# A change to a kernel

A Trainium2 kernel in Tile. Each change is traced through the code before it is run; then its result is given, and at the end why.

## The inputs

From the reference program:

~~~python
D_MODEL = 1024
BATCH = 1
SEQ = 1024
DEPTH = 1
PLE_DIM = 256
NORM_EPS = 1e-6
S5_WIDTH = 512
S5_GROUP = 16
S5_GROUPS = S5_WIDTH // S5_GROUP
S5_STATE = 64
S5_DT_MIN = 1e-3
S5_DT_MAX = 1e-1
LRU_WIDTH = 1280
LRU_HEADS = 10
LRU_HEAD_DIM = LRU_WIDTH // LRU_HEADS
LRU_C = 8.0
CONV_WIDTH = 4
IN_SPLITS = (
    S5_WIDTH,
    2 * S5_WIDTH,
    2 * S5_WIDTH + LRU_WIDTH,
    2 * S5_WIDTH + 2 * LRU_WIDTH,
    2 * S5_WIDTH + 2 * LRU_WIDTH + D_MODEL,
)
IN_COLS = 2 * S5_WIDTH + 2 * LRU_WIDTH + 2 * D_MODEL
kernel_name = 'hybrid_s5_rglru_gated_parallel'
~~~

The reference program's inputs, by name, type and shape:

~~~text
x: float32 [1, 1024, 1024]
p: float32 [1, 1, 1024, 256]
g_pre: float32 [1, 1024]
w_in: float32 [1, 1024, 5632]
s5_a_re: float32 [1, 32, 64]
s5_a_im: float32 [1, 32, 64]
s5_log_dt: float32 [1, 32]
s5_b_re: float32 [1, 32, 64, 16]
s5_b_im: float32 [1, 32, 64, 16]
s5_c_re: float32 [1, 32, 16, 64]
s5_c_im: float32 [1, 32, 16, 64]
s5_d: float32 [1, 512]
w_glu: float32 [1, 512, 1024]
w_bs: float32 [1, 512, 1024]
conv_w: float32 [1, 4, 1280]
conv_b: float32 [1, 1280]
lru_w_a: float32 [1, 10, 128, 128]
lru_b_a: float32 [1, 1280]
lru_w_x: float32 [1, 10, 128, 128]
lru_b_x: float32 [1, 1280]
lru_lambda: float32 [1, 1280]
w_bl: float32 [1, 1280, 1024]
w_out: float32 [1, 1024, 1024]
g_post: float32 [1, 1024]
w_ple: float32 [1, 256, 1024]
w_ple_gate: float32 [1, 1024, 1024]
~~~

## The kernel

This version passes the check below. Parts that the changes do not touch are left out, as marked.

~~~python
import math
from contextlib import ExitStack
import concourse.bass as bass
import concourse.tile as tile
from concourse import mybir
from concourse._compat import with_exitstack
from concourse.masks import make_identity
F32 = mybir.dt.float32
F32R = mybir.dt.float32r
I32 = mybir.dt.int32
AF = mybir.ActivationFunctionType
ALU = mybir.AluOpType
PSUM = bass.MemoryType.PSUM
DRAM = bass.MemoryType.DRAM
P = 128
NT = 1024
HT = 512
ND = 8
NS = 4
NL = 10
EPS = 1e-6
MAGIC = 12582912.0
# ... lines 23 to 25 left out
TWO_PI = (6.28125, 0.0019340515136718750, 1.2552365660667419e-06, -4.6957524e-10)
CPAR = (("g_pre", 8), ("g_post", 8), ("lam", 10), ("b_a", 10), ("b_x", 10), ("conv_b", 10), ("conv_w", 40))
SPAR = (("a_re", 48), ("a_im", 48), ("log_dt", 48), ("d_skip", 32), ("b", 1024), ("c", 1024))
F_ROWS = (0, 1, 4, 2, 5, 3, 6, 7)
def weight_plan():
    blocks, quads = [], []
    def chunk(names):
        first = len(blocks)
        blocks.extend(names)
        return (first, len(names))
    def cut(c):
        for o in range(0, c[1], 4):
            quads.append(("plain", c, o, min(4, c[1] - o)))
    def col(name, m, ks):
        return [(name, k, m) for k in ks]
    def plain(names):
        for o in range(0, len(names), 8):
            cut(chunk(names[o:o + 8]))
    for m in range(0, ND, 2):
        plain(col("w_ple", m, range(2)) + col("w_ple", m + 1, range(2)))
    lo, hi = range(4), range(4, ND)
    plain(col("w_in", 0, lo) + col("w_in", 1, lo))
    plain(col("w_in", 2, lo) + col("w_in", 0, hi))
    plain(col("w_in", 1, hi) + col("w_in", 2, hi))
    plain(col("w_in", 3, range(ND)))
    for m in (*range(36, 44), *range(28, 36), 4, 5):
        plain(col("w_in", m, range(ND)))
    def gated(m, head):
        c = chunk(col("w_in", m, range(ND)))
        quads.append(("plain", c, 0, 4))
        if head >= 0:
            plain([("w_a", head, 0), ("w_x", head, 0)])
        quads.append(("plain", c, 4, 4))
    for m in range(NL):
        gated(8 + m, m - 1)
        plain(col("w_in", 18 + m, range(ND)))
    gated(6, NL - 1)
    plain(col("w_in", 7, range(ND)))
    hi2 = range(8, NL)
    for ks in (lo, hi2, hi):
        if ks is hi2:
            plain([b for m in range(0, ND, 2) for b in col("w_bl", m, hi2)])
            continue
        for m in (0, 4):
            plain(col("w_bl", m, ks) + col("w_bl", m + 2, ks))
    for j in range(NS):
        plain(col("w_glu", 4 + j, range(NS)) + col("w_glu", j, range(NS)))
    for m in range(0, ND, 2):
        c0, c1 = (chunk(col("w_bl", m + i, range(8))) for i in range(2))
        for part in ("O2", "S1", "P", "S3", "S4", "A22"):
            if part == "P":
                plain(col("w_bl", m, hi2) + col("w_bl", m + 1, hi2))
            else:
                quads.append((part, c0, c1, 4))
    for n in range(0, ND, 2):
        plain([b for d in F_ROWS[n:n + 2] for b in col("w_bs", d, range(NS))])
    def outs(m, ks):
        cut(chunk(col("w_out", m, ks) + col("w_out", m + 2, ks)))
    for m, ks in ((0, lo), (4, lo), (0, hi)):
        outs(m, ks)
    for m in range(0, ND, 2):
        c0, c1 = (chunk(col("w_out", m + i, range(ND))) for i in range(2))
        quads.extend((part, c0, c1, 4) for part in ("O2", "S3", "S1", "O4" if m else "S4"))
    for m, ks in ((1, hi), (5, hi), (4, hi)):
        outs(m, ks)
    cs = [chunk(col("w_ple_gate", m, range(ND))) for m in range(ND)]
    for h in range(2):
        if not h:
            for ks in (lo, hi):
                cut(chunk(col("w_ple_gate", 0, ks) + col("w_ple_gate", 1, ks)))
        for c in cs[0 if h else 2:]:
            cut(c)
    return blocks, quads
BLOCKS, QUADS = weight_plan()
FIRST = ("O2",)
def chunk_users():
    last, begun = {}, {}
    for i, q in enumerate(QUADS):
        for c in q[1:2] if q[0] == "plain" else q[1:3]:
            if q[0] in FIRST or q[0] == "plain" and q[2] == 0:
                begun[c] = i
            last[begun[c], c] = i
    return last
LAST = chunk_users()
class Weights:
    RING = 6
    RAW = 4
    BY_DMA = ("w_bs", "w_out", "w_ple_gate")
    def __init__(self, ctx, tc, src):
        self.nc = tc.nc
        self.src = src
        self.rawp = ctx.enter_context(tc.tile_pool(name="wraw", bufs=self.RAW))
        self.tmp = ctx.enter_context(tc.tile_pool(name="wtmp", bufs=1))
        self.ring = ctx.enter_context(tc.tile_pool(name="wring", bufs=self.RING))
# ... lines 120 to 128 left out
    def load(self, c):
        if c[1] == 2:
            t = self.tmp.tile([P, 2 * P], F32, tag="rawg", name=f"wraw{self.loads}")
        else:
            t = self.rawp.tile([P, 8 * P], F32, tag="raw", name=f"wraw{self.loads}")
        self.loads += 1
        self.nc.sync.dma_start(t[:, :c[1] * P], self.src[:, c[0] * P:(c[0] + c[1]) * P])
        return t
    def fetch(self, upto):
        while self.fetched <= min(upto, len(QUADS) - 1):
            q = QUADS[self.fetched]
            need = 2 if q[0] in FIRST else 1 if q[0] == "plain" and q[2] == 0 else 0
            small = need == 1 and q[1][1] == 2
            live = self.live[small] = [i for i in self.live[small] if i >= len(self.done) - len(self.owed)]
            if need + len(live) > (1 if small else self.RAW):
                return
            for c in q[1:1 + need]:
                live.append(LAST[self.fetched, c])
                self.raws[c] = self.load(c)
            self.fetched += 1
    def sum(self, upto):
        G = self.nc.gpsimd
        while len(self.ready) <= min(upto, len(QUADS) - 1):
            i = len(self.ready)
            self.fetch(i)
            q = QUADS[i]
            s = self.sums
            if q[0] == "O2" and len(self.done) < i:
                return
            def add(name, a, b, op, into=None):
                if into is None:
                    s[name] = self.tmp.tile([P, HT], F32, tag=name, name=f"w{name}_{i}")
                else:
                    s[name] = s[into]
                G.tensor_tensor(s[name], s[a], s[b], op)
            if q[0] == "plain":
                _, c, o, n = q
                self.ready.append((self.raws[c][:, o * P:(o + n) * P], n))
                continue
            if q[0] in FIRST:
                r0, r1 = (self.raws[c] for c in q[1:3])
                s.update(A11=r0[:, :HT], A12=r0[:, HT:], A21=r1[:, :HT], A22=r1[:, HT:])
            if q[0] == "O2":
                self.lows(i)
                add("S1", "A21", "A22", ALU.add)
                add("S2", "S1", "A11", ALU.subtract)
            if q[0] in ("S4", "O4"):
                add("S4", "A12", "S2", ALU.subtract, "S2")
            if q[0] == "S3":
                add("S3", "A11", "A21", ALU.subtract, "A21")
            self.ready.append((s[q[0].replace("O", "S")], 4))
    def make(self, upto):
        nc = self.nc
        while len(self.done) <= min(upto, len(QUADS) - 1):
            i = len(self.done)
            self.sum(i)
            src, n = self.ready[i]
            t = self.ring.tile([P, 2, 4, P], F32R, tag="q", name=f"wq{i}")
            hi = t[:, 0].rearrange("p b m -> p (b m)")[:, :n * P]
            lo = t[:, 1].rearrange("p b m -> p (b m)")[:, :n * P]
            nc.scalar.activation(hi, src, AF.Copy)
            q = QUADS[i]
            if q[0] == "plain" and BLOCKS[q[1][0]][0] in self.BY_DMA and i < len(QUADS) - 2 * ND:
                nc.scalar.activation(lo, src, AF.Copy, scale=-1.0)
                nc.gpsimd.dma_start(lo.bitcast(F32), src, accum_op=ALU.add)
            else:
                self.owed.append((i, lo, src, hi))
            self.done.append(t)
    def lows(self, upto):
        while self.owed and self.owed[0][0] <= upto:
            _, lo, src, hi = self.owed.pop(0)
            self.nc.vector.tensor_tensor(lo, src, hi.bitcast(F32), ALU.subtract)
    def next(self):
        self.make(self.pos)
        self.lows(self.pos)
        t = self.done[self.pos]
        n = QUADS[self.pos][3]
        self.pos += 1
        return [(t[:, 0, b, :], t[:, 1, b, :]) for b in range(n)]
    def ahead(self, held=1):
        n = self.pos + self.RING - 1 - held
        self.make(n)
        self.lows(n - 1)
        self.fetch(n + 8)
        self.sum(n + 2)
# ... lines 214 to 224 left out
):
    nc = tc.nc
    V, S, G, T = nc.vector, nc.scalar, nc.gpsimd, nc.tensor
    const = ctx.enter_context(tc.tile_pool(name="const", bufs=1))
    dram = ctx.enter_context(tc.tile_pool(name="dram", bufs=1, space=DRAM))
    px = ctx.enter_context(tc.tile_pool(name="px", bufs=2, space=PSUM))
    wide_ctx = ExitStack()
    pw2 = wide_ctx.enter_context(tc.tile_pool(name="pw2", bufs=3, space=PSUM))
    W = Weights(ctx, tc, w)
    pages = ctx.enter_context(tc.tile_pool(name="pages", bufs=1))
    page_pool = {i: pages for i in range(14)}
    def page(i, name, dt=F32R):
        return page_pool[i].tile([P, 2 * NT], dt, tag=f"pg{i}", name=name)
    ple_d = dram.tile([ND, P, NT], F32, name="ple_d")
    sgl_d = dram.tile([ND, P, NT], F32, name="sgl_d")
    sgs_d = dram.tile([ND, P, NT], F32, name="sgs_d")
    sil_d = dram.tile([NS, P, NT], F32, name="sil_d")
    ms_d = dram.tile([ND, P, NT], F32, name="ms_d")
    u_d = dram.tile([NS, 8, 16, 8, P], F32, name="u_d")
    y_d = dram.tile([NS, 8, 8, 16, P], F32, name="y_d")
    pt_d = dram.tile([2, 8, 32 * P], F32, name="pt_d")
    def cst(shape, name, value=None, dt=F32):
        t = const.tile(shape, dt, name=name)
        if value is not None:
            V.memset(t, value)
        return t
# ... lines 251 to 265 left out
    HALF = [slice(0, HT), slice(HT, NT)]
    def split(hi, lo, src, eng=None):
        S.activation(hi, src, AF.Copy)
        (eng or V).tensor_tensor(lo, src, hi.bitcast(F32), ALU.subtract)
    def three(ps, wb, xb, start, stop, more=False, xl_last=False):
        (wh, wl), (xh, xl) = wb, xb
        T.matmul(ps, wh, xh, start=start, stop=False, skip_group_check=more)
        for a, b in ((wl, xh), (wh, xl)) if xl_last else ((wh, xl), (wl, xh)):
            T.matmul(ps, a, b, start=False, stop=stop and a is (wh if xl_last else wl), skip_group_check=more)
    def wide(name):
        return pw2.tile([P, NT], F32, tag="pw2", name=name)
    def bank(name):
        return pp.tile([P, HT], F32, tag="pp", name=name)
    bg = []
    def tick():
        for g in list(bg):
            if next(g, bg) is bg:
                bg.remove(g)
    def drain():
        while bg:
            tick()
    def plain(nk, rhs, name, halves=(0, 1), wblocks=None):
        ps = {h: bank(f"ps_{name}_{h}") for h in halves}
        k = 0
        while k < nk:
            if wblocks is None:
                W.ahead()
            for wb in (wblocks or W.next()):
                for h in halves:
                    three(ps[h], wb, rhs(k, h), k == 0, k == nk - 1)
                k += 1
            if wblocks is None:
                tick()
        return ps
    def two(nk, rhs, name, pre=lambda k: None, ps=None):
# ... lines 301 to 315 left out
        return ps
    def rows(rhs, name, nk=ND, between=lambda q: False):
        ps = wide(f"ps_{name}")
        k, held = 0, 1
# ... lines 320 to 329 left out
    def tok_rstd(v, ssqs, n, name, res, diag):
        nch = n // P
        ps = px.tile([P, HT], F32, tag="px", name=f"pst_{name}")
# ... lines 333 to 349 left out
        for h in range(n // HT):
            pb = px.tile([P, HT], F32, tag="px", name=f"psb_{name}_{h}")
# ... lines 352 to 354 left out
        yield
    def pexp(take, src, n):
        x0, kf, q, e, m1 = (take(n) for _ in range(5))
        si = take(n).bitcast(I32)
# ... lines 359 to 386 left out
    def weave(*gens):
        gens = list(gens)
        while gens:
            for g in list(gens):
                if next(g, weave) is weave:
                    gens.remove(g)
            yield
    def quarter(t):
        return t.rearrange("p (k n) -> p k n", n=HT)
    tc.swap_default_side()
    edge = ctx.enter_context(tc.tile_pool(name="edge", bufs=1))
    edge.tile([P, 120], F32, name="edge")
    s5x = ExitStack()
    sk = s5x.enter_context(tc.tile_pool(name="sk", bufs=1))
    pctx = ExitStack()
    prob = pctx.enter_context(tc.tile_pool(name="prob", bufs=1))
    pro = pctx.enter_context(tc.tile_pool(name="pro", bufs=1))
    x_half = [pool.tile([P, 4, NT], F32, name=f"xt{i}") for i, pool in enumerate((pro, prob))]
    def xt(k, s=slice(0, NT)):
        return x_half[k // 4][:, k % 4, s]
    def two_rows(i, name, dt=F32):
        return page(i, name, dt).rearrange("p (k n) -> p k n", k=2)
# ... lines 409 to 414 left out
    NPAR = sum(n for _, n in SPAR)
    NPT = NPAR - 2048
    pt = scratch[:, :NPT]
    braw = page(7, "braw", F32)
    ET = mybir.EngineType
    ctx.enter_context(tc.manual_schedule(engines={ET.PE, ET.DVE, ET.Activation, ET.Pool}))
    sgn = sk.tile([P, 1], F32, name="sgn")
    bb = sk.tile([P, 512], F32, name="bb")
    d_skip = sk.tile([16, 32], F32, name="d_skip")
    r8 = sk.tile([P, 16], F32, name="r8")
    sinp = sk.tile([P, 160], F32, name="sinp")
    cosp = sk.tile([P, 160], F32, name="cosp")
    pw = sk.tile([P, 2, 9, 32], F32, name="pw")
    toep = sk.tile([P, 4, P], F32, name="toep")
    tq = sk.tile([P, 4, 32], F32, name="tq")
# ... lines 430 to 432 left out
    warm = px.tile([P, HT], F32, tag="px", name="warm")
    for _ in range(8):
        T.matmul(warm[:, :P], ones, ones, start=True, stop=True)
    def load_x(ks):
        for k in ks:
            nc.sync.dma_start(xt(k), x[k * P:(k + 1) * P, :])
# ... lines 439 to 451 left out
    def weights(upto):
        W.make(upto)
        W.lows(upto)
# ... lines 455 to 462 left out
    def g32(t):
        return t.rearrange("p (g c) -> p g c", g=32)
    pw_r, pw_i = pw[:, 0], pw[:, 1]
    bb_1 = g32(bb)
    def s5_params():
        used = [NPT]
        def take(n):
            used[0] += n
            assert used[0] <= 2 * NT
            return scratch[:, used[0] - n:used[0]]
# ... lines 473 to 480 left out
        ex1, _ = yield from pexp(take, ex_in, 58)
# ... lines 482 to 507 left out
        def magnitude():
            mg_in = take(48)
            V.tensor_tensor(mg_in, pv["a_re"], dt, ALU.mult)
            yield
            V.tensor_scalar(mg_in[:, 32:48], mg_in[:, 32:48], 8.0, None, ALU.mult)
            yield
            ex2.extend((yield from pexp(take, mg_in, 48)))
# ... lines 515 to 530 left out
        S.activation(sn, ph, AF.Sin, scale=0.5)
        S.activation(cs, ph, AF.Sin, scale=-0.5, bias=halfpi)
# ... lines 533 to 574 left out
        G.tensor_tensor(zi, zi, den, ALU.mult)
        def wide(t, sign):
            if sign:
                s_ = take(32)
                G.tensor_tensor(s_, t, sgn.to_broadcast([P, 32]), ALU.mult)
                t = s_
            return t.unsqueeze(2).to_broadcast([P, 32, 16])
# ... lines 582 to 586 left out
        def powers_zoh():
            V.tensor_tensor(pz[:, 0], rv, z_r, ALU.mult)
            V.tensor_tensor(pt_[:, 0], iv, z_i, ALU.mult)
            V.tensor_tensor(pz[:, 0], pz[:, 0], pt_[:, 0], ALU.subtract)
            V.tensor_tensor(pz[:, 1], rv, z_i, ALU.mult)
            V.tensor_tensor(pt_[:, 1], iv, z_r, ALU.mult)
            V.tensor_tensor(pz[:, 1], pz[:, 1], pt_[:, 1], ALU.add)
            V.tensor_tensor(pz[:, 1], pz[:, 1], sgn.unsqueeze(2).to_broadcast([P, 8, 32]), ALU.mult)
# ... lines 595 to 601 left out
    turned = []
    def turn():
        pzt = turned[1]
        ps = px.tile([P, HT], F32, tag="px", name="pwT")
        for n in range(4):
            T.transpose(ps[:, n * P:(n + 1) * P], pzt[:, n * P:(n + 1) * P], ident)
        pzs = pzt[:, 1024:1536]
        S.activation(pzs, ps, AF.Copy)
        nc.sync.dma_start(pt_d.rearrange("r (h q) (g n) -> (q g) (r h) n", h=2, n=P),
                          pzs.rearrange("p (m n) -> p m n", n=P))
    prep = s5_params()
    def prep_all(n):
        for i, _ in enumerate(prep):
            if i % n == n - 1:
                yield
    adds = []
    def square(k):
        sq = sqs[k % 2][:, k // 2 % 2] if k else ssq
        if k in (1, 3):
            (V if k == 1 else G).tensor_tensor(sq, xt(k), xt(k), ALU.mult)
        else:
            S.activation(sq, xt(k), AF.Square)
        if k:
            adds.append(sq)
    def add_squares(left):
        while len(adds) > left:
            V.tensor_tensor(ssq, ssq, adds.pop(0), ALU.add)
    rb = []
    ssqs = [ssq]
    stats = tok_rstd(pro.tile([P, 4 * ND], F32, name="rs_pre"), ssqs, NT, "pre", rb, sdp[:, 1])
    hq = {}
    def hplain(k, h):
        hi, lo = hq[f"B{1 + k // 4}{1 + h}"]
        return hi[:, k % 4, :], lo[:, k % 4, :]
    def h_hi(k):
        for h in range(2):
            xs = xt(k, HALF[h])
            V.scalar_tensor_tensor(xs, xs, gpre[:, k:k + 1], rb[h], ALU.mult, ALU.mult)
            S.activation(hplain(k, h)[0], xs, AF.Copy)
    def h_lo(k):
        for h in range(2):
            hi, lo = hplain(k, h)
            (G if h and k else V).tensor_tensor(lo, xt(k, HALF[h]), hi.bitcast(F32), ALU.subtract)
    def h_pages(names):
        for n, i0 in names:
            hq[n] = [quarter(page(i0 + j, f"h{n}{j}")) for j in range(2)]
    rows_ps = []
    def evict(m):
        sb = ple_sb[m // 2][:, m % 2]
        S.activation(sb, rows_ps[m], AF.Copy)
        nc.sync.dma_start(ple_d[m], sb)
    A, E, Q = square, evict, weights
    plan = {0: ((A, 0), (A, 1)),
# ... lines 655 to 661 left out
    for m in range(ND):
        if m % 2 == 0:
            wb = W.next()
        ps = wide(f"ps_ple{m}")
        rows_ps.append(ps)
        for k in range(2):
# ... lines 668 to 690 left out
    def u_half(m, h, ps, up):
        up = up.rearrange("p (j k) -> p j k", j=8)
        S.activation(up.rearrange("p j k -> p k j"), ps.rearrange("p (k j) -> p k j", j=8), AF.Copy)
        nc.sync.dma_start(u_d[m].rearrange("g c j k -> (g c) j k")[:, :, 64 * h:64 * h + 64], up)
# ... lines 695 to 697 left out
    def u_col(t, k, wb):
        for h in range(2):
            three(us[t][:, HALF[h]], wb[k % 4], hplain(k, h), k == 0, k == ND - 1)
# ... lines 701 to 716 left out
    for t in range(3):
        wb = W.next()
# ... lines 719 to 723 left out
        for h in range(2):
            up = ups[:, 2 * t + h, :] if t < 2 else pro.tile([P, HT], F32, tag=f"up{h}", name=f"up{h}")
            u_half(t, h, us[t][:, HALF[h]], up)
    pctx.close()
    ev = s5x.enter_context(tc.tile_pool(name="ev", bufs=2))
    wk = s5x.enter_context(tc.tile_pool(name="wk", bufs=1))
    cc = wk.tile([P, 2, 512], F32, tag="cc", name="cc")
# ... lines 731 to 735 left out
    e_tab = {}
    def s5_ladders():
        t = page(6, "etab", F32)
        e1 = t[:, :512].rearrange("p (r i n) -> p r i n", r=2, i=16)
        e2 = t[:, 512:768].rearrange("p (r i n) -> p r i n", r=2, i=16)
        tm = t[:, 768:1024].rearrange("p (r i n) -> p r i n", r=2, i=16)
        e_tab[1], e_tab[2] = e1, e2
        for e, m0, steps in ((e1, 1, 4), (e2, 5, 3)):
            V.memset(e[:, 0, :, 0:1], 1.0)
            V.memset(e[:, 1, :, 0:1], 0.0)
            for m in range(steps):
                n = 1 << m
                er, ei = (v[:, m0 + m, :].unsqueeze(1).unsqueeze(3).to_broadcast([P, 2, 16, n]) for v in (cosv, sinv))
                src, dst, t_ = e[:, :, :, 0:n], e[:, :, :, n:2 * n], tm[:, :, :, :n]
                V.tensor_tensor(dst, src, er, ALU.mult)
                V.tensor_tensor(t_, src, ei, ALU.mult)
                V.tensor_tensor(dst[:, 0], dst[:, 0], t_[:, 1], ALU.subtract)
                V.tensor_tensor(dst[:, 1], dst[:, 1], t_[:, 0], ALU.add)
                if m % 2:
                    yield
    def s5_table(hb):
        tt = wk.tile([P, 2, 2, P], F32, tag="tt", name=f"tt{hb}", bufs=2)
        s5["tt", hb] = tt
        sb = wk.tile([P, 2, 2, P], F32, tag="sb", name=f"sb{hb}")
        for i in range(2):
            e1 = e_tab[1][:, :, 2 * hb + i].unsqueeze(2).to_broadcast([P, 2, 8, 16])
            e2 = e_tab[2][:, :, 2 * hb + i]
            for r, t in ((0, tt), (1, sb)):
                V.tensor_tensor(t[:, :, i].rearrange("p r (a b) -> p r a b", b=16),
                                e2[:, r].unsqueeze(1).unsqueeze(3).to_broadcast([P, 2, 8, 16]), e1, ALU.mult)
            yield
        V.tensor_tensor(tt[:, 0], tt[:, 0], sb[:, 1], ALU.subtract)
        V.tensor_tensor(tt[:, 1], tt[:, 1], sb[:, 0], ALU.add)
        yield
    wload = {}
    def s5_load(hb):
        if hb > 7:
            return
        t = page(2 + hb % 2, f"wn{hb}", F32).rearrange("p (s r n) -> p s r n", s=2, r=2)
        for r in range(2):
            nc.sync.dma_start(t[:, 0, r],
                              pt_d[r, :, HT * hb:HT * hb + HT].unsqueeze(0).to_broadcast([16, 8, HT]))
        nc.sync.dma_start(
            t[:, 1].rearrange("p r n -> p (r n)"),
            sbt[:, NT * hb:NT * hb + NT].unsqueeze(1).to_broadcast([16, 8, NT]))
        U = wk.tile([P, 4, P], F32, tag="U", name=f"U{hb}", bufs=2)
        nc.sync.dma_start(U, u_d[hb // 2][4 * (hb % 2):4 * (hb % 2) + 4].rearrange("g c j k -> (c j) g k"))
        wload[hb] = t, U
    def powers(t, hb, sl):
        return t[:, sl, 4 * hb:4 * hb + 4].rearrange("p d g -> p g d").unsqueeze(3)
    def s5_out_weights(hb):
        if hb == 0:
            G.tensor_tensor(cc[:, 0], cc[:, 0], sgn.to_broadcast([P, 512]), ALU.mult)
        ca = wk.tile([P, 4, 9, 16], F32, tag="ca", name=f"ca{hb}", bufs=2)
        s5["ca", hb] = ca
        t9 = wk.tile([P, 576], F32, tag="kt", name=f"t9_{hb}").rearrange("p (g d c) -> p g d c", g=4, d=9)
        pr, pi = (powers(t, hb, slice(0, 9)).to_broadcast([P, 4, 9, 16]) for t in (pw_r, pw_i))
        c1, c2 = (t[:, 4 * hb:4 * hb + 4, :].unsqueeze(2).to_broadcast([P, 4, 9, 16]) for t in (c_1, c_2))
        G.tensor_tensor(ca, pr, c1, ALU.mult)
        G.tensor_tensor(t9, pi, c2, ALU.mult)
        G.tensor_tensor(ca, ca, t9, ALU.subtract)
    def s5_main(hb, table, before):
        b, i0, g0 = hb // 2, 2 * hb, 4 * (hb % 2)
        ta = wk.tile([P, 2, 2, P], F32, tag="ta", name=f"ta{hb}")
        tb = wk.tile([P, 2, 2, P], F32, tag="tb", name=f"tb{hb}")
        tt = s5["tt", hb]
        ca = s5["ca", hb]
        wn, U = wload.pop(hb)
        V.tensor_tensor(wn[:, 0], wn[:, 0], wn[:, 1], ALU.mult)
        win = wn[:, 0, 0].rearrange("p (g n) -> p g n", g=4)
        V.tensor_tensor(wn[:, 0, 0], wn[:, 0, 0], wn[:, 0, 1], ALU.subtract)
        dd = wk.tile([16, 4, 16], F32, tag="dd", name=f"dd{hb}")
        G.tensor_tensor(
            dd, ident[:16, :16].unsqueeze(1).to_broadcast([16, 4, 16]),
            d_skip[:, 4 * hb:4 * hb + 4].unsqueeze(2).to_broadcast([16, 4, 16]), ALU.mult)
        yield
        before()
        s5_load(hb + 1)
        yield
        kt = wk.tile([P, 576], F32, tag="kt", name=f"kt{hb}")[:16, :HT].rearrange("p (g m) -> p g m", g=4)
        ps = px.tile([P, HT], F32, tag="px", name=f"pkt{hb}")
        for g in range(4):
            T.matmul(ps[32 * g:32 * g + 16, :P], bb_1[:, 4 * hb + g, :],
                     ca[:, g, 0:8, :].rearrange("p d c -> p (d c)"), start=True, stop=True, tile_position=(0, 32 * g))
        for g in range(4):
            S.activation(kt[:, g, :], ps[32 * g:32 * g + 16, :P], AF.Copy)
        V.tensor_tensor(kt[:, :, 0:16], kt[:, :, 0:16], dd, ALU.add)
        for j in range(8):
            nc.sync.dma_start(toep[j::8, :, 16 * j:P], kt[:, :, 0:P - 16 * j])
        yield
        pin = px.tile([P, 2, 2, P], F32, tag="px", name=f"pin{hb}")
        for g in range(4):
            T.matmul(pin[:, g // 2, g % 2, :], win[:, g, :], U[:, g, :], start=True, stop=True)
        next(table, None)
        yield
        pq = wk.tile([P, 4, P], F32, tag="pq", name=f"pq{hb}").rearrange("p (r i) n -> p r i n", r=2)
        for g2 in range(2):
            for r in range(2):
                S.activation(pq[64 * g2:64 * g2 + 64, r], pin[64 * r:64 * r + 64, :, g2, :], AF.Copy)
        q = wk.tile([P, 2, 2, P], F32, tag="q", name=f"q{hb}")
        cosb = tt[:, 0].unsqueeze(1).to_broadcast([P, 2, 2, P])
# ... lines 837 to 839 left out
        V.tensor_tensor(q[:, 0], ta[:, 0], tb[:, 1], ALU.add)
        V.tensor_tensor(q[:, 1], ta[:, 1], tb[:, 0], ALU.subtract)
        if hb < 7:
            s5_out_weights(hb + 1)
        yield
        for r in range(2):
            for i in range(2):
                V.tensor_tensor_scan(q[:, r, i], r8[:, i0 + i:i0 + i + 1].to_broadcast([P, P]), q[:, r, i], 0.0,
                                     ALU.mult, ALU.add)
        next(table, None)
        e = P - 1
        V.tensor_tensor(ta, q, cosb, ALU.mult)
# ... lines 852 to 854 left out
        for g2 in range(2):
            s = slice(64 * g2, 64 * g2 + 64)
            V.tensor_tensor(q[:64, :, g2, 1:], ta[s, 0, :, :e], tb[s, 1, :, :e], ALU.subtract)
            V.tensor_tensor(q[64:, :, g2, 1:], ta[s, 1, :, :e], tb[s, 0, :, :e], ALU.add)
        next(table, None)
        yield
        def finish():
            for _ in table:
                pass
            ysb = wk.tile([P, 4, P], F32, tag="ysb", name=f"ysb{hb}")
            ps = px.tile([P, HT], F32, tag="px", name=f"py{hb}")
            for g in range(4):
                o_ = ps[:, g * P:(g + 1) * P]
                T.matmul(o_, toep[:, g, :], U[:, g, :], start=True, stop=False)
                T.matmul(o_, ca[:, g, 1:9, :].rearrange("p d c -> p (d c)"), q[:, g // 2, g % 2, :],
                         start=False, stop=True)
            S.activation(ysb.rearrange("p g k -> p (g k)"), ps, AF.Gelu_apprx_tanh)
            for g in range(4):
                nc.sync.dma_start(y_d[b][:, g0 + g], ysb[:, g])
        return finish
    def s5_all():
        for _ in prep:
            yield
        for _ in range(3):
            yield
        yield from s5_ladders()
        turned[0]()
        yield
        yield
        turn()
        yield
        s5_load(0)
        yield from s5_table(0)
        s5_out_weights(0)
        before = lambda: None
        for hb in range(8):
            before = yield from s5_main(hb, s5_table(hb + 1) if hb < 7 else iter(()), before)
        yield
        before()
    def light(wm, dst, silu, tile, **kw):
        ps = rows(hplain, f"L{wm}", **kw)
        t = tile(f"sg_{wm}")
        S.activation(t, ps, AF.Sigmoid)
        if silu:
            V.tensor_tensor(t, t, ps, ALU.mult)
        if dst is not None:
            nc.sync.dma_start(dst, t)
        return t
    def ev_tile(name):
        return ev.tile([P, NT], F32, tag="c", name=name)
    u3 = rows(hplain, "u3")
    def u_last():
        up = ev_tile("up3")
        for h in range(2):
            u_half(3, h, u3[:, HALF[h]], up[:, HALF[h]])
        yield
    bg.append(u_last())
    bg.append(s5_all())
    for m in range(ND):
        light(36 + m, sgl_d[m], False, ev_tile)
    for m in range(ND):
        light(28 + m, sgs_d[m], False, ev_tile)
    for m in range(2):
        light(4 + m, sil_d[m], True, ev_tile)
    drain()
    s5x.close()
    lctx = ExitStack()
    l1 = lctx.enter_context(tc.tile_pool(name="l1", bufs=1))
    yl, yl_raw = {}, {}
    yr = []
    def yrow(k):
        if k % 2 == 0:
            yr.append(page(6 + k // 2, f"yr{k // 2}", F32).rearrange("p (k n) -> p k n", k=2))
        return yr[k // 2][:, k % 2]
    bops = {}
    def bop(name, i, j):
        bops[name] = [quarter(page(n, f"b{name}{n}")) for n in (i, j)]
    bop("B11", 2, 3)
    def bq(q, k):
        return yr[(k + 4 * (q // 20)) // 2][:, k % 2, HALF[q % 10 - 1]]
    def bsplit(name, k, src):
        hi, lo = bops[name]
        split(hi[:, k, :], lo[:, k, :], src)
    def lru_head(m):
        w_ = [conv_w[:, 4 * m + j:4 * m + j + 1] for j in range(4)]
        c = l1.tile([P, NT], F32, tag="c", name=f"c{m}", bufs=2)
        g = l1.tile([P, NT], F32, tag="g", name=f"g{m}", bufs=2)
        r, i, ta, sq = (l1.tile([P, NT], F32, tag=n, name=f"{n}{m}") for n in ("r", "i", "ta", "sq"))
        chl = l1.tile([P, 2, NT], F32R, tag="chl", name=f"chl{m}")
        def conv(ps):
            S.activation(c, ps, AF.Identity, scale=w_[3], bias=conv_b[:, m:m + 1])
            for d in (1, 2, 3):
                V.scalar_tensor_tensor(c[:, d:], ps[:, :NT - d], w_[3 - d], c[:, d:], ALU.mult, ALU.add)
        def early():
            yield
            for h in range(2):
                split(chl[:, 0, HALF[h]], chl[:, 1, HALF[h]], c[:, HALF[h]])
        def gate(ps):
            S.activation(sq, ps, AF.Sigmoid)
            V.tensor_tensor(g, sq, ps, ALU.mult)
        held = []
        def gates(h):
            if h == 0:
                held.extend(W.next())
            for t, b, bias in ((r, held[0], b_a), (i, held[1], b_x)):
                ps = px.tile([P, HT], F32, tag="px", name=f"pg{m}{h}")
                three(ps, b, (chl[:, 0, HALF[h]], chl[:, 1, HALF[h]]), True, True)
                S.activation(t[:, HALF[h]], ps, AF.Sigmoid, bias=bias[:, m:m + 1])
            if h == 1:
                bg.append(late())
            return h == 0
        def late():
# ... lines 967 to 977 left out
            t = yrow(m) if m < 8 else l1.tile([P, NT], F32, tag=f"yr{m}", name=f"yr{m}")
# ... lines 979 to 996 left out
    def gel_load():
        for i in range(2):
            gel.append(page(10 + i, f"gel{i}", F32).rearrange("p (b n) -> p b n", b=2))
        for b in range(NS):
            nc.sync.dma_start(gel[b // 2][:, b % 2].rearrange("p (j k) -> p j k", j=8),
                              y_d[b].rearrange("j g c k -> (g c) j k"))
    light(6, sil_d[2], True, lambda name: l1.tile([P, NT], F32, tag="c", name=name, bufs=2), between=between)
    sil3 = light(7, None, True, lambda name: l1.tile([P, 2, NT], F32R, tag="chl", name=name).bitcast(F32)[:, 0])
# ... lines 1005 to 1012 left out
    pp = ctx.enter_context(tc.tile_pool(name="pp", bufs=6, space=PSUM))
    rp = ctx.enter_context(tc.tile_pool(name="rp", bufs=1))
    page_pool.update({i: rp for i in (14, 15, 16, 17, 18)})
    h2 = ctx.enter_context(tc.tile_pool(name="h2", bufs=1))
    geo = []
    def gel_build():
        for _ in range(3):
            yield
        for b in range(NS):
            t = page(12 + b, f"geo{b}").rearrange("p (s n) -> p s n", s=2)
            geo.append(t)
            S.activation(t[:, 0], gel[b // 2][:, b % 2], AF.Copy)
            yield
            V.tensor_tensor(t[:, 1], gel[b // 2][:, b % 2], t[:, 0].bitcast(F32), ALU.subtract)
            yield
    def bprod(ps, name, start):
        W.ahead()
        hi, lo = bops[name]
        for k, wb in enumerate(W.next()):
            three(ps, wb, (hi[:, k, :], lo[:, k, :]), start and k == 0, k == 3, not start)
    def btail(ps, wb, h, start):
        for k, w_ in zip((8, 9), wb):
            three(ps, w_, (yl[k][:, 0, HALF[h]], yl[k][:, 1, HALF[h]]), start and k == 8, k == 9, not start)
    def brow(d, h, gt, ps):
        V.tensor_tensor(gt, gt, ps, ALU.mult)
        nc.sync.dma_start(ms_d[d][:, HALF[h]], gt)
    def b21_ops():
        bop("B21", 0, 1)
        for k in range(4):
            bsplit("B21", k, bq(21, k))
            if k % 2:
                yield
# ... lines 1045 to 1047 left out
    xs = [px.tile([P, HT], F32, tag="px", name=f"bX{p}") if p < 2 else bank(f"bX{p}") for p in range(4)]
    gts = []
    for p_ in range(4):
# ... lines 1051 to 1053 left out
        if p_ < 2:
            gts.append(h2.tile([P, NT], F32, tag=f"g{p_}", name=f"bg{p_}"))
# ... lines 1056 to 1059 left out
        wb = W.next()
# ... lines 1061 to 1063 left out
    for p_ in range(4):
# ... lines 1065 to 1070 left out
    def t_ops():
        for k in range(4):
            t = btmp[:, k % 2, :]
            V.tensor_tensor(t, bq(22, k), bq(11, k), ALU.subtract)
            bsplit("T2", k, t)
            yield
            V.tensor_tensor(bq(21, k), bq(21, k), t, ALU.subtract)
            yield
        for k in range(4):
            bsplit("T1", k, bq(11, k))
            yield
    ysf = [page(10 + i, f"ysf{i}", F32).rearrange("p (k n) -> p k n", k=2) for i in range(2)]
    def ysr(j):
        return ysf[j // 2][:, j % 2]
# ... lines 1085 to 1089 left out
    def ger(k, h):
        return geo[k][:, 0, HALF[h]], geo[k][:, 1, HALF[h]]
    def brows(rhs, name, nk):
        ps = [bank(f"ps_{name}{h}") for h in range(2)]
        for k in range(nk):
            if k % 4 == 0:
                W.ahead()
                wb = W.next()
            for h in range(2):
                three(ps[h], wb[k % 4], rhs(k, h), k == 0, k == nk - 1)
            if k % 2:
                tick()
        return ps
    def by_slot(t, h):
        return t.rearrange("p (k j) -> p j k", j=8)[:, 4 * h:4 * h + 4]
    def slots(ps):
        return ps.rearrange("p (j k) -> p j k", j=4)
    for j in range(NS):
        t, y = et[:, j % 2], ysr(j)
        for h, ps in enumerate(brows(ger, f"eb{j}", NS)):
            S.activation(by_slot(t, h), slots(ps), AF.Sigmoid)
        V.tensor_tensor(t, t, y, ALU.mult)
        for h, ps in enumerate(brows(ger, f"ea{j}", NS)):
# ... lines 1113 to 1115 left out
    def late_ops():
        for name, i, j, q in (("T3", 12, 13, 12), ("B22", 14, 15, 22), ("T4", 0, 1, 21)):
            bop(name, i, j)
            for k in range(4):
                bsplit(name, k, bq(q, k))
            yield
        yield
        for j in range(NS):
            ys.append(page(PG[(16, 17, 18, 0)[j]], f"ys{j}").rearrange("p (s n) -> p s n", s=2))
            for h in range(2):
                split(ys[j][:, 0, HALF[h]], ys[j][:, 1, HALF[h]], ysr(j)[:, HALF[h]])
                yield
    PG = (9, 18, 11, 2, 3, 16, 17, 4, 5, 12, 13, 10, 14, 15, 0, 1, 6, 7, 8)
# ... lines 1129 to 1133 left out
    def sgs_load():
        n = len(gls)
        if n < ND:
            g = gsp[n // 2 % 2][:, n % 2]
            nc.sync.dma_start(g, sgs_d[F_ROWS[n]])
            gls.append(g)
    def bmul(ps, name, held=1):
        W.ahead(held)
        hi, lo = bops[name]
        for k, b in enumerate(W.next()):
            three(ps, b, (hi[:, k, :], lo[:, k, :]), False, k == 3, True)
    for p_ in range(4):
        m, u = 2 * p_, bu[:, p_, :]
        ga = h2.tile([P, NT], F32, tag="g0", name=f"ga{p_}")
        gb = h2.tile([P, NT], F32, tag="g1", name=f"gb{p_}")
# ... lines 1149 to 1154 left out
        z, w_, v = (bank(f"b{n}{p_}") for n in "ZWV")
# ... lines 1156 to 1163 left out
        wb = W.next()
# ... lines 1165 to 1181 left out
    def quads8(idx, name):
        t = [[quarter(page(idx[2 * s + q], f"{name}{s}{q}")) for q in range(2)] for s in range(2)]
        return lambda s, k: t[s][k // 4][:, k % 4, :]
    mgt = []
    def mgrow(d):
        return mgt[d // 2][:, d % 2]
    def mg(q, k):
        return mgrow(k + 4 * (q // 20))[:, HALF[q % 10 - 1]]
    mop = {}
    def op(name, i):
        mop[name] = [quarter(page(PG[i + s], f"m{name}{s}")) for s in range(2)]
    def lagged(lo, src, hi):
        S.activation(hi, src, AF.Copy)
        late.append((lo, src, hi))
        flush(1)
    def flush(n=0):
        while len(late) > n:
            lo, src, hi = late.pop(0)
            V.tensor_tensor(lo, src, hi.bitcast(F32), ALU.subtract)
    def op_split(name, k, src):
        lagged(mop[name][1][:, k, :], src, mop[name][0][:, k, :])
    op("B11", 7)
# ... lines 1204 to 1209 left out
    def t_raw(k):
        q11, q12, q22, t = mg(11, k), mg(12, k), mg(22, k), tmp[:, k % 2, :]
        V.tensor_tensor(q11, q12, q11, ALU.subtract)
        V.tensor_tensor(t, q22, q11, ALU.subtract)
        op_split("T2", k, t)
        V.tensor_tensor(q12, q22, q12, ALU.subtract)
        op_split("T3", k, q12)
        V.tensor_tensor(mg(21, k), mg(21, k), t, ALU.subtract)
        flush()
    def ysr_(k, h):
        return ys[k][:, 0, HALF[h]], ys[k][:, 1, HALF[h]]
    def ms_load(n):
        if n < ND:
            msr[n] = h2.tile([P, NT], F32, tag=f"g{n % 2}", name=f"msr{n}")
            nc.sync.dma_start(msr[n], ms_d[F_ROWS[n]])
    def t_row(k):
        yield
        t_raw(k)
    def b11_row(k):
        for _ in range(4):
            yield
        op_split("B11", k, mg(11, k))
        flush()
# ... lines 1233 to 1235 left out
        for h, ps in enumerate(brows(ysr_, f"F{d}", NS)):
# ... lines 1237 to 1250 left out
    def x1(k, h):
        return x1p[k // 2][:, k % 2, HALF[h]]
    def t1_ops():
        op("T1", 16)
        for k in range(4):
            if k == 3:
                yield
                yield
            op_split("T1", k, mg(11, k))
            if k:
                flush()
                yield
    def b22_ops():
        op("B22", 7)
        for k in range(4):
            op_split("B22", k, mg(22, k))
            if k % 2:
                flush()
                yield
    def last_op():
        op("T4", 12)
        for k in range(4):
            op_split("T4", k, mg(21, k))
            if k % 2:
                yield
        flush()
        for i in (3, 4, 5, 6):
            x1p.append(page(PG[i], f"x1{i}", F32).rearrange("p (k n) -> p k n", k=2))
        for k in range(ND):
            nc.sync.dma_start(x1p[k // 2][:, k % 2], x[k * P:(k + 1) * P, :])
    mix = {1: [None] * 2, 0: [None] * 2}
    sq, ssq = ([t[:, HALF[i]] for i in range(2)] for t in (
        h2.tile([P, NT], F32, tag=f"g{j}", name=n) for j, n in enumerate(("sq", "ssq"))))
    counts, pending = [0, 0], [[], []]
    def mixt(row, h):
        if mix[h][row // 4] is None:
            mix[h][row // 4] = quarter(page(PG[((0, 2), (18, 11))[h][row // 4]], f"mix{h}{row // 4}", F32))
        return mix[h][row // 4][:, row % 4, :]
    def square(h, src):
        n = counts[h]
        counts[h] += 1
        if n == 0:
            S.activation(ssq[h], src, AF.Square)
        else:
            add_square(h)
            S.activation(sq[n % 2], src, AF.Square)
            pending[h].append(sq[n % 2])
    def add_square(h):
        for t in pending[h]:
            V.tensor_tensor(ssq[h], ssq[h], t, ALU.add)
        pending[h].clear()
    def product(ps, name, start, then=lambda: None):
        W.ahead()
        hi, lo = mop[name]
        for k, wb in enumerate(W.next()):
            three(ps, wb, (hi[:, k, :], lo[:, k, :]), start and k == 0, k == 3, not start)
        then()
        tick()
    def first_ops():
        t_raw(3)
        yield
        yield from t1_ops()
    bg.append(first_ops())
    xs = [bank(f"oX{p}") for p in range(4)]
    for p_ in range(4):
        def keep():
            S.activation(mixt(2 * p_, 1), xs[p_], AF.Copy)
            if p_ > 1:
                S.activation(mixt(2 * p_, 0), xs[p_], AF.Copy)
        product(xs[p_], "B11", True, keep)
    bg.append(b22_ops())
    for p_ in range(2):
# ... lines 1323 to 1326 left out
    for p_ in range(4):
        u, c21, c22 = mixt(2 * p_, 1), mixt(2 * p_ + 1, 0), mixt(2 * p_ + 1, 1)
        ps = bank(f"oY{p_}")
# ... lines 1330 to 1333 left out
        ps = bank(f"oZ{p_}")
        product(ps, "T3", True)
        V.tensor_tensor(c21, u, ps, ALU.add)
        ps = bank(f"oW{p_}")
# ... lines 1338 to 1341 left out
        ps = bank(f"oV{p_}")
# ... lines 1343 to 1360 left out
        for _ in st:
# ... lines 1362 to 1373 left out
        def rhs(k, _):
            return hl(0, k), hl(1, k)
# ... lines 1376 to 1389 left out
            def finish(ps, cs):
                S.activation(sb[:, cs], ps, AF.Sigmoid)
                V.tensor_tensor(sb[:, cs], sb[:, cs], pl[:, cs], ALU.mult)
                V.tensor_tensor(sb[:, cs], sb[:, cs], x1(m, h)[:, cs], ALU.add)
                nc.sync.dma_start(out[m * P:(m + 1) * P, h * HT + cs.start:h * HT + cs.stop], sb[:, cs])
# ... lines 1395 to 1417 left out
        c, ps = mixt(row, 0), bank(f"oV{row}")
# ... lines 1419 to 1427 left out
def kernel(**inputs):
# ... lines 1429 to 1432 left out
    def cols(v):
        return v.reshape(-1, P).T
    blocks = []
# ... lines 1436 to 1440 left out
    def states(v):
        return np.concatenate([np.tile(v.T, (2, 1)), v.reshape(16, P).T], axis=1)
    def stacked(re, im):
        def rows(t):
            return t.transpose(1, 0, 2).reshape(64, 512)
        return np.concatenate([np.concatenate([rows(t) for t in (re, im)]),
                               np.concatenate([rows(t) for t in (im, re)])], axis=1)
    v = {
# ... lines 1449 to 1458 left out
        "d_skip": np.tile(a["s5_d"][0].reshape(32, 16).T, (8, 1)),
# ... lines 1460 to 1475 left out
    aps = [
        nc.dram_tensor(n, t.shape, mybir.dt.from_np(t.dtype), kind="ExternalInput").ap()
        for n, t in arrays.items()
    ]
    aps.append(nc.dram_tensor("out_t", (NT, NT), F32, kind="ExternalOutput").ap())
# ... lines 1481 to 1485 left out
~~~

## The check

Each version is built for the chip and then run in the instruction-level simulator with its race detector on. The run must end, and the outputs must be finite and agree with the reference within bounds. A version can fail by a data race, a semaphore race, a deadlock, NaN or inf, wrong values, a read of memory that it has not written, or a refusal by the build. The simulator fills memory that was never written with NaN and refuses most reads of bytes that still belong to an earlier tile. Tile gives a tile its slot at its first write; tiles of one tag take their slots in the order in which the code first writes them, while other ready work may be reordered; a deadlock over slots is found when the kernel is built.

## Change 1, to the kernel above

~~~diff
--- before.py
+++ after.py
@@ -27,8 +27,9 @@
 CPAR = (("g_pre", 8), ("g_post", 8), ("lam", 10), ("b_a", 10), ("b_x", 10), ("conv_b", 10), ("conv_w", 40))
 SPAR = (("a_re", 48), ("a_im", 48), ("log_dt", 48), ("d_skip", 32), ("b", 1024), ("c", 1024))
 F_ROWS = (0, 1, 4, 2, 5, 3, 6, 7)
+PAIRS = (30, 32, 34)
 def weight_plan():
-    blocks, quads = [], []
+    blocks, quads, light = [], [], set()
     def chunk(names):
         first = len(blocks)
         blocks.extend(names)
@@ -48,8 +49,16 @@
     plain(col("w_in", 2, lo) + col("w_in", 0, hi))
     plain(col("w_in", 1, hi) + col("w_in", 2, hi))
     plain(col("w_in", 3, range(ND)))
-    for m in (*range(36, 44), *range(28, 36), 4, 5):
+    for m in (4, 5, *range(36, 44), *range(28, PAIRS[0])):
         plain(col("w_in", m, range(ND)))
+    for m in PAIRS:
+        c = chunk(col("w_in", m, range(ND)))
+        light.add(c)
+        cut(c)
+    for m in PAIRS:
+        c0, c1 = (chunk(col("w_in", m + i, range(ND))) for i in range(2))
+        light.add(c0)
+        quads.extend((part, c0, c1, 4) for part in ("O2", "S1", "S3", "S4", "A22"))
     def gated(m, head):
         c = chunk(col("w_in", m, range(ND)))
         quads.append(("plain", c, 0, 4))
@@ -95,8 +104,8 @@
                 cut(chunk(col("w_ple_gate", 0, ks) + col("w_ple_gate", 1, ks)))
         for c in cs[0 if h else 2:]:
             cut(c)
-    return blocks, quads
-BLOCKS, QUADS = weight_plan()
+    return blocks, quads, light
+BLOCKS, QUADS, LIGHT = weight_plan()
 FIRST = ("O2",)
 def chunk_users():
     last, begun = {}, {}
@@ -153,6 +162,7 @@
             self.fetch(i)
             q = QUADS[i]
             s = self.sums
+            light = q[1] in LIGHT
             if q[0] == "O2" and len(self.done) < i:
                 return
             def add(name, a, b, op, into=None):
@@ -160,7 +170,7 @@
                     s[name] = self.tmp.tile([P, HT], F32, tag=name, name=f"w{name}_{i}")
                 else:
                     s[name] = s[into]
-                G.tensor_tensor(s[name], s[a], s[b], op)
+                (self.nc.vector if light else G).tensor_tensor(s[name], s[a], s[b], op)
             if q[0] == "plain":
                 _, c, o, n = q
                 self.ready.append((self.raws[c][:, o * P:(o + n) * P], n))
@@ -173,7 +183,7 @@
                 add("S1", "A21", "A22", ALU.add)
                 add("S2", "S1", "A11", ALU.subtract)
             if q[0] in ("S4", "O4"):
-                add("S4", "A12", "S2", ALU.subtract, "S2")
+                add("S4", "A12", "S2", ALU.subtract, "A12" if light else "S2")
             if q[0] == "S3":
                 add("S3", "A11", "A21", ALU.subtract, "A21")
             self.ready.append((s[q[0].replace("O", "S")], 4))
@@ -188,7 +198,8 @@
             lo = t[:, 1].rearrange("p b m -> p (b m)")[:, :n * P]
             nc.scalar.activation(hi, src, AF.Copy)
             q = QUADS[i]
-            if q[0] == "plain" and BLOCKS[q[1][0]][0] in self.BY_DMA and i < len(QUADS) - 2 * ND:
+            if q[0] in ("plain", "A22") and (q[1] in LIGHT or BLOCKS[q[1][0]][0] in self.BY_DMA
+                                             and i < len(QUADS) - 2 * ND):
                 nc.scalar.activation(lo, src, AF.Copy, scale=-1.0)
                 nc.gpsimd.dma_start(lo.bitcast(F32), src, accum_op=ALU.add)
             else:
@@ -243,6 +254,7 @@
     u_d = dram.tile([NS, 8, 16, 8, P], F32, name="u_d")
     y_d = dram.tile([NS, 8, 8, 16, P], F32, name="y_d")
     pt_d = dram.tile([2, 8, 32 * P], F32, name="pt_d")
+    h_d = dram.tile([ND, P, NT], F32, name="h_d")
     def cst(shape, name, value=None, dt=F32):
         t = const.tile(shape, dt, name=name)
         if value is not None:
@@ -642,6 +654,7 @@
         for h in range(2):
             hi, lo = hplain(k, h)
             (G if h and k else V).tensor_tensor(lo, xt(k, HALF[h]), hi.bitcast(F32), ALU.subtract)
+        nc.sync.dma_start(h_d[k], xt(k))
     def h_pages(names):
         for n, i0 in names:
             hq[n] = [quarter(page(i0 + j, f"h{n}{j}")) for j in range(2)]
@@ -808,24 +821,26 @@
         G.tensor_tensor(
             dd, ident[:16, :16].unsqueeze(1).to_broadcast([16, 4, 16]),
             d_skip[:, 4 * hb:4 * hb + 4].unsqueeze(2).to_broadcast([16, 4, 16]), ALU.mult)
-        yield
         before()
         s5_load(hb + 1)
+        if hb == 7:
+            h_load(2, "T2", "B22")
         yield
         kt = wk.tile([P, 576], F32, tag="kt", name=f"kt{hb}")[:16, :HT].rearrange("p (g m) -> p g m", g=4)
         ps = px.tile([P, HT], F32, tag="px", name=f"pkt{hb}")
         for g in range(4):
             T.matmul(ps[32 * g:32 * g + 16, :P], bb_1[:, 4 * hb + g, :],
                      ca[:, g, 0:8, :].rearrange("p d c -> p (d c)"), start=True, stop=True, tile_position=(0, 32 * g))
+        pin = px.tile([P, 2, 2, P], F32, tag="px", name=f"pin{hb}")
+        for g in range(4):
+            T.matmul(pin[:, g // 2, g % 2, :], win[:, g, :], U[:, g, :], start=True, stop=True)
         for g in range(4):
             S.activation(kt[:, g, :], ps[32 * g:32 * g + 16, :P], AF.Copy)
         V.tensor_tensor(kt[:, :, 0:16], kt[:, :, 0:16], dd, ALU.add)
         for j in range(8):
             nc.sync.dma_start(toep[j::8, :, 16 * j:P], kt[:, :, 0:P - 16 * j])
-        yield
-        pin = px.tile([P, 2, 2, P], F32, tag="px", name=f"pin{hb}")
-        for g in range(4):
-            T.matmul(pin[:, g // 2, g % 2, :], win[:, g, :], U[:, g, :], start=True, stop=True)
+        if hb == 7:
+            h_load(6, "T4", "B21")
         next(table, None)
         yield
         pq = wk.tile([P, 4, P], F32, tag="pq", name=f"pq{hb}").rearrange("p (r i) n -> p r i n", r=2)
@@ -875,19 +890,21 @@
     def s5_all():
         for _ in prep:
             yield
-        for _ in range(3):
-            yield
+        yield
+        turned[0]()
+        yield
+        turn()
+        yield
+        s5_load(0)
+        h_load(7, "T1", "B12")
         yield from s5_ladders()
-        turned[0]()
-        yield
-        yield
-        turn()
-        yield
-        s5_load(0)
+        h_load(8, "T3", "B11")
         yield from s5_table(0)
         s5_out_weights(0)
         before = lambda: None
         for hb in range(8):
+            if hb == 6:
+                bg.append(t_early())
             before = yield from s5_main(hb, s5_table(hb + 1) if hb < 7 else iter(()), before)
         yield
         before()
@@ -908,16 +925,109 @@
         for h in range(2):
             u_half(3, h, u3[:, HALF[h]], up[:, HALF[h]])
         yield
+    lf = {}
+    def t_subs(n, a, b):
+        for k in range(4):
+            V.tensor_tensor(lf[n][:, k], lf[a][:, k], lf[b][:, k], ALU.subtract)
+            if k % 2:
+                yield
+    def t_early():
+        yield from t_subs("T1", "T1", "T3")
+        while "T2" not in lf:
+            yield
+        yield
+        yield
+        yield from t_subs("T2", "T2", "T1")
+    def h_load(i, t, n):
+        lf[t] = quarter(page(i, f"f{t}", F32))
+        for k in range(4):
+            nc.sync.dma_start(lf[t][:, k], h_d[4 * (n[1] == "2") + k][:, HALF[n[2] == "2"]])
     bg.append(u_last())
     bg.append(s5_all())
+    for m in range(2):
+        light(4 + m, sil_d[m], True, ev_tile)
     for m in range(ND):
         light(36 + m, sgl_d[m], False, ev_tile)
-    for m in range(ND):
+    for m in range(PAIRS[0] - 28):
         light(28 + m, sgs_d[m], False, ev_tile)
-    for m in range(2):
-        light(4 + m, sil_d[m], True, ev_tile)
     drain()
     s5x.close()
+    gctx = ExitStack()
+    gp = gctx.enter_context(tc.tile_pool(name="gp", bufs=1))
+    page_pool.update({i: gp for i in (14, 15, 16, 17)})
+    lop = {"T2": [3, 14], "T1": [15, 16], "T3": [17, 2], "T4": [7, 8]}
+    def lpage(n, i):
+        lop[n][i] = quarter(page(lop[n][i], f"l{n}{i}"))
+    def t_low(n):
+        for k in range(4):
+            V.tensor_tensor(lop[n][1][:, k, :], lf[n][:, k], lop[n][0][:, k, :].bitcast(F32), ALU.subtract)
+    def t_high(n):
+        lpage(n, 0)
+        for k in range(4):
+            S.activation(lop[n][0][:, k, :], lf[n][:, k], AF.Copy)
+    def t_build():
+        t_high("T2")
+        lpage("T2", 1)
+        t_low("T2")
+        yield
+        t_high("T1")
+        lpage("T1", 1)
+        t_low("T1")
+        yield
+        yield from t_subs("T3", "T2", "T3")
+        t_high("T3")
+        yield from t_subs("T4", "T4", "T2")
+        lpage("T3", 1)
+        lpage("T4", 0)
+        for k in range(4):
+            S.activation(lop["T4"][0][:, k, :], lf["T4"][:, k], AF.Copy)
+        t_low("T3")
+        yield
+        lpage("T4", 1)
+        t_low("T4")
+    def lprod(ps, op, start):
+        W.ahead()
+        for k, wb in enumerate(W.next()):
+            three(ps, wb, (op[0][:, k, :], op[1][:, k, :]), start and k == 0, k == 3, not start)
+    def gate_out(m, h, t, src):
+        S.activation(t, src, AF.Sigmoid)
+        nc.sync.dma_start(sgs_d[m - 28][:, HALF[h]], t)
+    bg.append(t_build())
+    lu = quarter(page(9, "lu", F32))
+    for p_, m in enumerate(PAIRS):
+        x_ = wide(f"lX{p_}")[:, HALF[0]]
+        o = gp.tile([P, NT], F32, tag="c", name=f"lo{p_}", bufs=2)[:, HALF[0]]
+        lprod(x_, hq["B11"], True)
+        S.activation(lu[:, p_], x_, AF.Copy)
+        tick()
+        tick()
+        lprod(x_, hq["B21"], False)
+        gate_out(m, 0, o, x_)
+        tick()
+        tick()
+    for p_, m in enumerate(PAIRS):
+        z, w_ = (v[:, HALF[i]] for v in (wide(f"lZ{p_}"),) for i in range(2))
+        c = gp.tile([P, NT], F32, tag="c", name=f"lc{p_}", bufs=2)
+        gb, o = (c[:, HALF[i]] for i in range(2))
+        u = lu[:, p_]
+        lprod(z, lop["T2"], True)
+        V.tensor_tensor(z, z, u, ALU.add)
+        S.activation(u, z, AF.Copy)
+        tick()
+        lprod(w_, lop["T1"], True)
+        S.activation(gb, w_, AF.Copy)
+        V.tensor_tensor(w_, w_, u, ALU.add)
+        tick()
+        lprod(z, lop["T3"], False)
+        V.tensor_tensor(gb, gb, z, ALU.add)
+        gate_out(m + 1, 1, gb, gb)
+        tick()
+        lprod(w_, hq["B22"], False)
+        gate_out(m, 1, u, w_)
+        lprod(z, lop["T4"], False)
+        gate_out(m + 1, 0, o, z)
+    drain()
+    gctx.close()
     lctx = ExitStack()
     l1 = lctx.enter_context(tc.tile_pool(name="l1", bufs=1))
     yl, yl_raw = {}, {}
~~~

### Trace

1. Hunks in order.
- `weight_plan`: columns 4 and 5 move first. Columns 30, 32, 34 become light plain chunks, then three pairs `O2,S1,S3,S4,A22`. LIGHT is returned.
- `sum`: light sums go to the vector engine, and light S4 lands in A12.
- `make`: light plain and A22 quads take the accumulate DMA.
- `h_d` is a new DRAM tile, written in `h_lo`.
- `s5_main`: a yield goes, `pin` matmuls move ahead of the `kt` copies, and `h_load` fills pages 2 and 6 at hb 7.
- `s5_all`: `turn` precedes the ladders; `h_load` fills pages 7 and 8; `t_early` joins at hb 6.
- New phase: pool `gp` (pages 14-17, tag c), page 9 `lu`, `wide` tiles lX and lZ, stores to `sgs_d`.

2. Weight order against use. Quads run 4, 5, 36..43, 28, 29, then 30/32/34 (two quads each), then five per pair. The code calls `light(4+m)` for two, `light(36+m)` for eight, and `light(28+m)` for `PAIRS[0] - 28` = 2. The X loop makes two `lprod` per column, the next loop five. They agree, and `gated(8, -1)` follows as `lru_head(0)` expects.

3. Algebra. Chunk c0 is column m: A11 for k 0-3, A12 for k 4-7; c1 gives A21, A22. S1=A21+A22, S2=S1-A11, S3=A11-A21, S4=A12-S2.
- Pages load T1=B12, T3=B11, T2=B22, T4=B21; `h_load` picks row block from `n[1]` and half from `n[2]`, matching `B{1 + k // 4}{1 + h}`.
- `t_subs` gives T1=B12-B11, T2=B22-T1, T3=T2-B11=B22-B12, T4=B21-T2.
- First loop: u=A11·B11, then +A12·B21 is row m half 0.
- Second: z=S2T2+u, copied to u; w=S1T1, gb=w, w+=u; z+=S3T3; gb+=z is row m+1 half 1; w+=S4B22 is row m half 1; z+=A22T4 is row m+1 half 0.
These are the Winograd sums with T4 negated. `sgs_d[m - 28]` covers 2..7, and lights cover 0 and 1. Every row is written.

4. PSUM accumulation after vector writes. z is opened by a start matmul over all 512 columns, so its bits are set. Then `V.tensor_tensor(z, z, u, ALU.add)` rewrites data only. The Trainium skill's PSUM page states that vector writes leave the bits alone, so `lprod(z, lop["T3"], False)` adds. z and w_ are separate 2 KiB banks of one `wide` tile, so w_'s start cannot clear z. Each add reads one PSUM operand, in fp32. Six 4 KiB tiles rotate through three slots, each used up before the third next.

5. Does S4 into A12, or S3 into A21, destroy something still needed? A12 has one use, S4. A21 is read by S1 before S3 overwrites it. S2 survives for its owed low part, which is why S4 need not wait for that. Tags S1 and S2 have one buffer: the next O2 returns from `sum` while `len(self.done) < i`, then runs `self.lows(i)`, so all readers of old S1/S2 are issued before the new first write. A22 is `r1[:, HT:]` and never overwritten.

6. Raw slots, 4. At the first O2, index i, the plain chunks end at i-5, i-3, i-1 and went by DMA, so nothing is owed and `i >= len(done) - len(owed)` drops all three: 2 fits. At the second O2 the earlier pair ends at i-1; at most its two chunks count: 2+2=4. Could DMA quads break the count, with S4 owed and A22 already done? `ahead` makes one quad and then `lows(n - 1)`; with S4 owed, done-owed equals A22's index, so both chunks stay live until that call clears S4. Closed. `LAST[self.fetched, c]` exists because O2 and offset-0 plain quads set `begun`.

7. Accumulate DMA: `lo` gets -hi from the scalar engine, then `accum_op=ALU.add` of src. Tile orders that through lo's write and read. The DMA page warns about accumulates overlapping another access of the same bytes; the later access is the matmul, which waits on the DMA.

8. `h_d`. `h_lo(k)` stores `xt(k)` after `h_hi` has scaled both halves. Nothing printed rewrites xt later, and the read is a tracked DRAM tile. The lines calling `h_lo` are left out; k must run over 0..7, because `lo` is needed for all.

9. Page reuse.
- Page 7 (`braw`): loaded after `for _ in prep` is exhausted and after `turn`. Lines 731-735 come earlier in program order.
- Page 8: loaded after ladders and turn; ladders read `cosv`, `sinv` and page 6. The definitions of the scratch views are left out.
- Page 6 (`etab`): `s5_table(7)` is exhausted by `finish` of hb 6, which is `before()` in `s5_main(7)`, ahead of both `h_load` calls.
- Page 2: wn6's last reader is pin6, issued in `s5_main(6)`.
- Page 3: wn7, used before `drain()`.
`powers_zoh` before the ladders only shortens lives; the ladders write etab and read tables from prep.

10. Pages in `t_build`. T4[0] takes page 7 after `t_low("T1")`, the last read of lf T1. T3[1] takes page 2 after both `t_subs` that read lf T2. T4[1] takes page 8 after `t_low("T3")`. Each old tile's last access precedes the new first write in program order, so no slot cycle. The build takes 7 yields plus the end; the X loop gives 3·4 = 12 ticks, so all four operands exist before the second loop. `lu` on page 9 is freed before `yrow(6)`.

11. `t_early` joins at hb 6; pages 7 and 8 are loaded by then. It yields until `"T2"` is in `lf`, set at hb 7, while `s5_all` keeps advancing, also in `drain`. No endless loop.

12. `s5_main` reorder. px has two slots: before() uses py, then pkt, then pin. pkt's slot comes from pin(hb-1), read by `pq`; pin's from py(hb-1), read by the Gelu inside `before()`. The copies of pkt and pin follow in program order. `toep` is rewritten only after `before()`, its last reader. wn products precede pin on the vector engine and Tile adds the wait.

13. Space. gp holds 4·8 + 2·4 = 40 KiB, opened after `s5x.close()`. `l1` opens at the same point later with c 8, g 8, r/i/ta/sq 16, chl 8, that is 40, plus yr8 and yr9 8 = 48 KiB. So gp fits.

14. Weighing. Algebra, slots, order and space all close. The riskiest new access is the load into page 8 over whatever the omitted scratch lines keep there; `h_load(8, "T3", "B11")` standing after the exhausted prep, `turn` and `s5_ladders` closes it as far as the printed lines go. The forecast is a pass, with omitted lines as the remaining doubt.

Verdict before the run: it passes the check (chance of passing: 83 in 100).

### Result

The version passed the check.

## Why change 1 passed

A near version read memory that it had not written, or went out of bounds:

~~~text
RuntimeError: Attempt to read data for sbuf tensor lT41_2529 (id: 264) accessed memory that's potentially conflicting with
  - fB11_998 (line 248, id: 90)
~~~

From that version to this one (the hunks that bear on the fault; 2 others are left out):

~~~diff
--- before.py
+++ after.py
@@ -897,11 +897,13 @@
         yield
         s5_load(0)
-        h_load(7, "B12")
+        h_load(7, "T1", "B12")
         yield from s5_ladders()
-        h_load(8, "B11")
+        h_load(8, "T3", "B11")
         yield from s5_table(0)
         s5_out_weights(0)
         before = lambda: None
         for hb in range(8):
+            if hb == 6:
+                bg.append(t_early())
             before = yield from s5_main(hb, s5_table(hb + 1) if hb < 7 else iter(()), before)
         yield
@@ -924,9 +926,21 @@
             u_half(3, h, u3[:, HALF[h]], up[:, HALF[h]])
         yield
-    hf = {}
-    def h_load(i, n):
-        hf[n] = quarter(page(i, f"f{n}", F32))
+    lf = {}
+    def t_subs(n, a, b):
         for k in range(4):
-            nc.sync.dma_start(hf[n][:, k], h_d[4 * (n[1] == "2") + k][:, HALF[n[2] == "2"]])
+            V.tensor_tensor(lf[n][:, k], lf[a][:, k], lf[b][:, k], ALU.subtract)
+            if k % 2:
+                yield
+    def t_early():
+        yield from t_subs("T1", "T1", "T3")
+        while "T2" not in lf:
+            yield
+        yield
+        yield
+        yield from t_subs("T2", "T2", "T1")
+    def h_load(i, t, n):
+        lf[t] = quarter(page(i, f"f{t}", F32))
+        for k in range(4):
+            nc.sync.dma_start(lf[t][:, k], h_d[4 * (n[1] == "2") + k][:, HALF[n[2] == "2"]])
     bg.append(u_last())
     bg.append(s5_all())
@@ -943,31 +957,33 @@
     page_pool.update({i: gp for i in (14, 15, 16, 17)})
     lop = {"T2": [3, 14], "T1": [15, 16], "T3": [17, 2], "T4": [7, 8]}
-    lf = {"T1": hf["B12"], "T2": hf["B22"], "T3": hf["B11"], "T4": hf["B21"]}
     def lpage(n, i):
         lop[n][i] = quarter(page(lop[n][i], f"l{n}{i}"))
-    def t_high(n, k):
-        S.activation(lop[n][0][:, k, :], lf[n][:, k], AF.Copy)
+    def t_low(n):
+        for k in range(4):
+            V.tensor_tensor(lop[n][1][:, k, :], lf[n][:, k], lop[n][0][:, k, :].bitcast(F32), ALU.subtract)
+    def t_high(n):
+        lpage(n, 0)
+        for k in range(4):
+            S.activation(lop[n][0][:, k, :], lf[n][:, k], AF.Copy)
     def t_build():
-        for n in ("T2", "T1", "T3"):
-            lpage(n, 0)
+        t_high("T2")
         lpage("T2", 1)
+        t_low("T2")
+        yield
+        t_high("T1")
         lpage("T1", 1)
-        for n, a, b in (("T1", "T1", "T3"), ("T2", "T2", "T1"), ("T3", "T2", "T3"), ("T4", "T4", "T2")):
-            for k in range(4):
-                V.tensor_tensor(lf[n][:, k], lf[a][:, k], lf[b][:, k], ALU.subtract)
-                if n != "T4":
-                    t_high(n, k)
-                if k % 2:
-                    yield
-        for n, m, i in (("T2", "T3", 1), ("T1", "T4", 0), ("T3", "T4", 1), ("T4", None, 0)):
-            for k in range(4):
-                V.tensor_tensor(lop[n][1][:, k, :], lf[n][:, k], lop[n][0][:, k, :].bitcast(F32), ALU.subtract)
-                if m and k == 3:
-                    lpage(m, i)
-                if k % 2:
-                    yield
-            if n == "T1":
-                for k in range(4):
-                    t_high("T4", k)
+        t_low("T1")
+        yield
+        yield from t_subs("T3", "T2", "T3")
+        t_high("T3")
+        yield from t_subs("T4", "T4", "T2")
+        lpage("T3", 1)
+        lpage("T4", 0)
+        for k in range(4):
+            S.activation(lop["T4"][0][:, k, :], lf["T4"][:, k], AF.Copy)
+        t_low("T3")
+        yield
+        lpage("T4", 1)
+        t_low("T4")
     def lprod(ps, op, start):
         W.ahead()
~~~

The riskiest place is `t_build`, which is advanced only by `tick()`. If it lags, `lprod` is traced before the operand's writes, and the matmul reads bytes that still belong to the page's old tile. The passing `t_build` yields after T2, after T1, twice each in the `t_subs` of T3 and T4, and after `t_low("T3")`. That is 7 yields, so the eighth resumption finishes it, inside the first loop's 3·4 = 12 ticks.

The near version yielded 4·2 = 8 times while subtracting and 4·2 = 8 times while making low parts. Before the first pair's `lprod(z, lop["T4"], False)` there are 12 + 3 = 15 ticks. The fifteenth stops at the fifteenth yield, with T4's low part written only for k = 0 and 1. The likely reader in the message is the matmul of k = 2: `lT41` sits on page 8, where `fB11` was.

The cure moves the T1 and T2 subtractions into `t_early`, which `drain()` exhausts before the phase, and yields less often in the rest. The rule, from the code and the message, is that a read traced ahead of its write still finds the earlier tile's bytes.

On a chip. No chip run of this version is shown, and a pass in the simulator leaves that open.

The trace in hindsight. The forecast was right. Step 10 decided it: "The build takes 7 yields plus the end" against "3·4 = 12 ticks" recounts correctly, and the near version fails at exactly that margin, with 16 yields against 15 ticks. Step 11 correctly has `t_early` finished in `drain()`, which step 10 relies on. One count in it is false, without effect on the verdict: step 1 says of `s5_main` that "a yield goes", but the diff removes two, the one before `before()` and the one before the `pin` matmuls. Steps 8 and 9 rested on left-out lines for the calls of `h_lo` and for the scratch views, and step 9's remark on `powers_zoh` supposed what `turned[0]` holds. The pass settles those doubts for the simulator only. The trace named no second fault.

To carry over. When operands are built by a generator advanced by ticks, count its yields up to each operand's last write against the ticks issued before the first instruction that reads it, down to the single k slice.
